# A change to a kernel

A Trainium2 kernel in raw Bass. Each change is traced through the code before it is run; then its result is given, and at the end why.

## The inputs

From the reference program:

~~~python
D_MODEL = 1024
BATCH = 1
SEQ = 512
DEPTH = 2
N_BRANCHES = 4
BRANCH_WIDTH = D_MODEL // 4
HEAD_DIM = 64
N_HEADS = BRANCH_WIDTH // HEAD_DIM
HGRN_CHUNK = 64
IDX_HEADS = 8
IDX_DIM = 32
TOPK_MAX = 256
Q_BLOCK = 128
ROPE_THETA = 10000.0
RWKV_W_LORA = 32
RWKV_A_LORA = 32
RWKV_V_LORA = 32
RWKV_G_LORA = 64
RWKV_COLS = 3 * BRANCH_WIDTH + RWKV_W_LORA + RWKV_A_LORA + RWKV_G_LORA
D_FF = 4 * D_MODEL
NORM_EPS = 1e-6
RWKV_GN_EPS = 64e-5
MASK_VALUE = -1e30
COL_SIZES = (
    BRANCH_WIDTH, BRANCH_WIDTH, BRANCH_WIDTH, BRANCH_WIDTH,
    BRANCH_WIDTH, BRANCH_WIDTH, BRANCH_WIDTH,
    IDX_HEADS * IDX_DIM, IDX_DIM, IDX_HEADS,
    RWKV_COLS,
    BRANCH_WIDTH, BRANCH_WIDTH, BRANCH_WIDTH, N_HEADS,
    N_BRANCHES * D_MODEL,
)
IN_COLS = sum(COL_SIZES)
kernel_name = 'hybrid_gated_hgrn2_dsa_rwkv7_fox'
F32 = jnp.float32
_drawn_inputs = setup_inputs
def setup_inputs(seed: int = 0) -> dict:
    key = jax.random.key(seed)
    ks = jax.random.split(key, 32)
    W = BRANCH_WIDTH
    def nrm(k, shape, scale):
        return scale * jax.random.normal(k, shape, F32)
    def gain(k, n):
        return 1.0 + nrm(k, (DEPTH, n), 0.02)
    return {
        'x': nrm(ks[0], (BATCH, SEQ, D_MODEL), 1.0),
        'norm_mix_pre': gain(ks[1], D_MODEL),
        'norm_mix_post': gain(ks[2], D_MODEL),
        'norm_mlp_pre': gain(ks[3], D_MODEL),
        'norm_mlp_post': gain(ks[4], D_MODEL),
        'w_in': nrm(ks[5], (DEPTH, D_MODEL, IN_COLS), D_MODEL ** -0.5),
        'w_branch': nrm(ks[6], (DEPTH, N_BRANCHES, W, D_MODEL), W ** -0.5),
        'w_out': nrm(ks[7], (DEPTH, D_MODEL, D_MODEL), D_MODEL ** -0.5),
        'hgrn_lb_logits': nrm(ks[8], (DEPTH, W), 1.0),
        'hgrn_norm_w': gain(ks[9], HEAD_DIM),
        'fox_f_bias': 2.0 + nrm(ks[10], (DEPTH, N_HEADS), 0.5),
        'rwkv_mu': jax.random.uniform(ks[11], (DEPTH, RWKV_COLS), F32),
        'rwkv_w0': -3.0 + nrm(ks[12], (DEPTH, W), 1.0),
        'rwkv_w2': nrm(ks[13], (DEPTH, RWKV_W_LORA, W), 0.5 * RWKV_W_LORA ** -0.5),
        'rwkv_a0': nrm(ks[14], (DEPTH, W), 0.5),
        'rwkv_a2': nrm(ks[15], (DEPTH, RWKV_A_LORA, W), RWKV_A_LORA ** -0.5),
        'rwkv_g2': nrm(ks[16], (DEPTH, RWKV_G_LORA, W), RWKV_G_LORA ** -0.5),
        'rwkv_k_k': 0.85 + nrm(ks[17], (DEPTH, W), 0.05),
        'rwkv_k_a': 1.0 + nrm(ks[18], (DEPTH, W), 0.05),
        'rwkv_r_k': nrm(ks[19], (DEPTH, N_HEADS, HEAD_DIM), 0.1),
        'rwkv_ln_w': gain(ks[20], W),
        'rwkv_ln_b': nrm(ks[21], (DEPTH, W), 0.02),
        'rwkv_v0': nrm(ks[22], (DEPTH - 1, W), 0.5),
        'rwkv_v1': nrm(ks[23], (DEPTH - 1, W, RWKV_V_LORA), W ** -0.5),
        'rwkv_v2': nrm(ks[24], (DEPTH - 1, RWKV_V_LORA, W), RWKV_V_LORA ** -0.5),
        'w_up': nrm(ks[25], (DEPTH, D_MODEL, D_FF), D_MODEL ** -0.5),
        'w_down': nrm(ks[26], (DEPTH, D_FF, D_MODEL), D_FF ** -0.5),
    }
def setup_inputs(seed=0):
    import zlib
    import numpy as np
    out = dict(_drawn_inputs(seed))
    spreads = {}
    factors = {'norm_mlp_pre': 2.72,
     'norm_mlp_post': 2.907,
     'hgrn_norm_w': 13.517,
     'rwkv_ln_w': 19.107,
     'rwkv_ln_b': 18.539,
     'norm_mix_post': 2.749,
     'fox_f_bias': 5.521,
     'rwkv_r_k': 4.058}
    for name, (base, spread) in spreads.items():
        noise = np.random.default_rng([zlib.crc32(name.encode()), seed]).standard_normal(out[name].shape)
        drawn = base * np.exp(spread * noise) if base else spread * noise
        out[name] = jnp.asarray(drawn.astype(out[name].dtype))
    for name, factor in factors.items():
        out[name] = (out[name] * factor).astype(out[name].dtype)
    return out
~~~

## The kernel

This version passes the check below. Parts that the changes do not touch are left out, as marked.

~~~python
import numpy as np
import concourse.bass as bass
from concourse import mybir
from contextlib import ExitStack
LAYERS, T, D = 2, 512, 1024
P = 128
KT = D // P
W = D // 4
HD = 64
H = W // HD
NT = T // P
FT = W // P
IH, IDIM, TOPK = 8, 32, min(256, T // 4)
DFF = 4 * D
QUARTERS = 4
EPS, GN_EPS = 1e-6, 64e-5
# ... lines 17 to 54 left out
def schedule():
    reach, taken, gated = {}, {}, {}
    at = 0
    def place(key, steps, limit):
        nonlocal at
        at = max(at, min(at + steps, END[INDEX[limit]]))
# ... lines 61 to 64 left out
        at = max(at, end)
# ... lines 66 to 85 left out
    all_of("C", ("cl", 0))
# ... lines 87 to 98 left out
    all_of("D", ("dv", 1))
# ... lines 100 to 108 left out
        "b_att": (1, 1), "c_start": 8, "c_prep": (4, 4, 4, 20), "c_mask": 3, "c_level": (1, 1), "c_out": (2, 2, 2), "c_norm": 4,
        "d_prep": 4, "d_att": (2, 2)}
REACH, TAKEN_TO, GATED_TO = schedule()
PC, _n = {}, 0
for name, n in (("pre", 8), ("post", 8), ("mpre", 8), ("mpost", 8), ("hgw", 1), ("lb0", 2), ("lb1", 2),
                ("foxb", 1), ("mu", 7), ("w0", 2), ("a0", 2), ("kk", 2), ("ka", 2), ("rk", 2), ("lnw", 2),
                ("lnb", 2), ("v0", 2), ("flag", 1)):
    PC[name] = _n
    _n += n
NPAR = _n
# ... lines 119 to 125 stand in the diff
LEVELS = [2 ** i for i in range(7)]
def constants():
    c = np.zeros((P, NCON), np.float32)
    i, j = np.arange(P)[:, None], np.arange(P)[None, :]
    put = lambda name, v: c.__setitem__((slice(None), slice(CC[name], CC[name] + v.shape[1])), v)
    put("ident", (i == j) * 1.0)
    put("ones", np.ones((P, P)))
    put("blk", (i // HD == j // HD) * 1.0)
    def rot(dim):
        half, r = dim // 2, j % dim
        return np.where((r < half) & (i == j + half), -1.0, 0.0) + np.where((r >= half) & (i == j - half), 1.0, 0.0)
    put("roth", rot(HD))
    put("roti", rot(IDIM))
    put("rep", (i == j % IDIM) * 1.0)
    put("reprot", (rot(IDIM)[:, :IDIM])[:, np.arange(P) % IDIM])
    put("cneg", np.where(j > i, NEG, 0.0))
    put("slt", (i < j) * 1.0)
    put("sle", (i <= j) * 1.0)
    put("sgt", (i > j) * 1.0)
    sel = np.zeros((P, H))
    for h in range(H):
# ... lines 147 to 152 stand in the diff
        same = i // (2 * n) == j // (2 * n)
        m[:, 0, k] = same & (i % (2 * n) < n) & (j % (2 * n) >= n)
        m[:, 1, k] = m[:, 0, k].T
    rope = np.zeros((P, 4, T), np.float32)
    for k, dim in enumerate((HD, IDIM)):
        inv = (1.0 / (np.float32(10000.0) ** (np.arange(0, dim, 2, dtype=np.float32) / np.float32(dim)))).astype(np.float32)
        ang = np.arange(T, dtype=np.float32)[None, :] * inv[:, None]
        rope[:, 2 * k] = np.tile(np.cos(ang), (2 * P // dim, 1))
        rope[:, 2 * k + 1] = np.tile(np.sin(ang), (2 * P // dim, 1))
    return c, m.reshape(P, -1), rope.reshape(P, -1)
# ... lines 163 to 165 left out
    def at(self, layer, k):
        return self.handle, layer * self.per_layer + k
    def up(self, times=1):
        self.count += times
        return self.handle, 1
def trunk_kernel(nc, x_in, wproj, wmerge, wrest, par_in, con_in, mask_in, rope_in, out):
# ... lines 172 to 174 left out
    MUL, ADD, SUB = ALU.mult, ALU.add, ALU.subtract
    ctx = ExitStack()
    with ctx:
# ... lines 178 to 180 left out
        def signal(name, per_layer):
            signals.append(Signal(ctx.enter_context(nc.semaphore(name)), name, per_layer))
            return signals[-1]
        x = sb("x", [P, KT, T])
        hn = [sb(f"hn_{n}", [P, KT, T], f32r) for n in ("hi", "lo")]
        y = [sb(f"y_{n}", [P, 2, FT, T], f32r) for n in ("hi", "lo")]
# ... lines 187 to 189 left out
        slab = sb("slab", [P, 20, FT * T])
        assert nc.sbuf_base == slab0 + 20 * FT * T * 4
        acc = slab[:, 16:20, :].rearrange("p a (t n) -> p (a t) n", n=T)
        mix = slab[:, 0:4, :].rearrange("p a (t n) -> p (a t) n", n=T)
        u = [nc.alloc_sbuf_tensor_at(f"u_{n}", [P, KT, T], f32r, offset=slab0 + (8 + 4 * i) * FT * T * 4)
# ... lines 195 to 198 left out
        tmp = sb("tmp", [P, 4, T])
        rstd = sb("rstd", [P, T])
        small = sb("small", [P, T])
# ... lines 202 to 205 left out
        v1st = sb("v1st", [P, FT, T])
        ps = [ctx.enter_context(nc.psum_tensor(f"bank{i}", [P, 512], f32)) for i in range(8)]
        def S(i, half=None):
            v = slab[:, i, :].rearrange("p (t n) -> p t n", t=FT)
            return v if half is None else v[:, half, :]
        def C(name, lo=0, hi=P, n=P):
            return con[lo:hi, CC[name]:CC[name] + n]
# ... lines 213 to 229 left out
        def half(i):
            return slab[:, i // 2, (i % 2) * T:(i % 2 + 1) * T]
# ... lines 232 to 239 left out
        cleared = ctx.enter_context(nc.semaphore("buffers_cleared"))
        carrier = ctx.enter_context(nc.semaphore("wait_carrier"))
        stored = ctx.enter_context(nc.semaphore("out_stored"))
        rope_in_ = signal("rope_loaded", 16)
        w_arrived = [ctx.enter_context(nc.semaphore(f"weights_arrived_{s}")) for s in range(2)]
        par_loaded = signal("params_loaded", 16)
        x_tiles = signal("x_updated", 2 * KT)
        X0 = KT + 1
        dense_done = signal("dense_done", MLP0 + 16 * QUARTERS)
        w_hi_done = signal("weights_hi_ready", CHUNKS)
# ... lines 250 to 260 stand in the diff
        a_prep = signal("a_gate_logit_ready", 1)
        a_ln = signal("a_log_gate_ready", 1)
        a_diff = signal("a_decay_exponents_ready", 8)
        a_exp = signal("a_decays_ready", 9)
        a_ops = signal("a_level_operands_ready", 9)
        a_sc = signal("a_scores_ready", 8 * NT)
        a_sc_used = signal("a_scores_taken", 8 * NT)
        a_tr = signal("a_keys_transposed", 4)
        a_tr_used = signal("a_keys_taken", 4)
        a_o = signal("a_outputs_ready", NT)
        a_o_used = signal("a_outputs_taken", NT)
        a_su = signal("a_state_update_ready", NT)
# ... lines 273 to 280 stand in the diff
        b_iwt = signal("b_index_weights_transposed", 1)
        b_rot = signal("b_rotated", 7)
        b_rep = signal("b_index_key_replicated", 1)
        b_rope = signal("b_rope_done", 7)
        b_ix = signal("b_index_scores_ready", IH * 3)
        b_relu = signal("b_relu_done", IH * 3)
        b_acc = signal("b_index_scores_used", IH * 3)
        b_iwc = signal("b_index_weights_copied", 1)
        at_lg = signal("logits_ready", 32)
        at_mx = signal("logits_masked", 32)
# ... lines 291 to 313 left out
        c_kkr = signal("c_key_rnorm_ready", 1)
# ... lines 315 to 325 left out
        c_xxu = signal("c_level_inverse_taken", 11 * NT)
        c_b = signal("c_rhs_ready", NT)
        c_bu = signal("c_rhs_taken", NT)
        c_u = signal("c_solution_ready", NT)
        c_uu = signal("c_solution_taken", NT)
        c_y = signal("c_outputs_ready", NT)
        c_yu = signal("c_outputs_taken", NT)
        c_s = signal("c_state_update_ready", NT)
        c_st = signal("c_state_ready", NT + 1)
        c_mean = signal("c_mean_ready", 2)
# ... lines 336 to 343 stand in the diff
        y_hi = signal("attention_hi_ready", 2 * NT)
        acc0 = signal("acc_cleared", 1)
        u_ready = signal("hidden_ready", 4 + 8 * QUARTERS)
        block = ctx.enter_context(nc.Block())
        ONCE = 16 * 2
        @block.sync
        def _(sp):
            sp.dma_start(con[:, :], con_in).then_inc(once, 16)
            NM = 2 * len(LEVELS) * P
            sp.dma_start(slab[:, 0:2, :].rearrange("p a n -> p (a n)")[:, 0:NM], mask_in).then_inc(once, 16)
# ... lines 354 to 369 left out
        def _(pe):
# ... lines 371 to 373 left out
            with pe.Fori(0, LAYERS) as L:
# ... lines 375 to 420 left out
                def norm_sum(j, m):
                    pe.wait_ge(*squared.at(L, j * KT + m + 1))
                    mm(ps[4][:, :], C("ones"), tmp[:, m % 2, :], start=m == 0, stop=m == KT - 1).then_inc(*sumsq.up())
# ... lines 424 to 426 left out
                def attention(which, q, k, v, pt):
                    base = 16 * which
                    def logits(i):
# ... lines 430 to 437 left out
                        if not last:
                            ins = mm(ps[4 + i % 2][:, b * P:n], C("ident"), C("cneg"), start=False, stop=True)
# ... lines 440 to 453 left out
                    for i in range(16):
# ... lines 455 to 460 left out
                        for j in range(i // H + 1):
                            ins = pe.transpose(ps[6][:, j * P:(j + 1) * P], S(6 + i % 4 // 2, i % 2)[:, j * P:(j + 1) * P],
                                               C("ident"))
# ... lines 464 to 492 left out
                for c in range(NT):
# ... lines 494 to 497 left out
                    for t in range(FT):
                        ins = pe.transpose(ps[4][:, t * P:(t + 1) * P], S(5)[:, t, c * P:(c + 1) * P], C("ident"))
                    ins.then_inc(*a_tr.up())
                    dense(("a_keys", c + 1))
                AT = [slab[:, 16 + c // 2, (c % 2) * T:(c % 2 + 1) * T] for c in range(NT)]
# ... lines 503 to 524 left out
                for t in range(FT):
                    mm(ps[4 + t][:, :], C("blk"), S(19, t), start=True, stop=True).then_inc(*a_ss.up())
# ... lines 527 to 530 left out
                for tt in range(NT):
                    ins = pe.transpose(ps[7][:, tt * P:(tt + 1) * P], small[:, tt * P:(tt + 1) * P], C("ident"))
                ins.then_inc(*b_iwt.up())
                for r, (src, t, con_name) in enumerate(((8, 0, "roth"), (8, 1, "roth"), (9, 0, "roth"), (9, 1, "roth"),
# ... lines 535 to 537 left out
                    mm(ps[4 + r % 2][:, :], C(con_name), S(src, t), start=True, stop=True).then_inc(*b_rot.up())
                    dense(("b_rope", r))
                mm(ps[6][:, :], C("rep", 0, IDIM), small[0:IDIM, :], start=True, stop=True).then_inc(*b_rep.up())
                pe.wait_ge(*b_rope.at(L, 5))
                mm(ps[4][:, :], C("reprot", 0, IDIM), small[0:IDIM, :], start=True, stop=True).then_inc(*b_rot.up())
# ... lines 543 to 558 left out
                dense("C")
# ... lines 560 to 579 left out
                for t in range(FT):
                    pe.wait_ge(*c_sq.at(L, t + 1))
                    mm(ps[6 + t][:, :], C("blk"), S(5, t), start=True, stop=True).then_inc(*c_ss.up())
                dense(("c_prep", 2))
                for t in range(FT):
                    pe.wait_ge(*c_vgs.at(L, 2))
                    pe.wait_ge(*c_sq.at(L, 3 + t))
                    mm(ps[4 + t][:, :], C("blk"), S(0, t), start=True, stop=True).then_inc(*c_ss.up())
# ... lines 588 to 590 left out
                for src in (8, 5, 14):
                    for half in range(2):
                        if n_tr >= 4:
                            pe.wait_ge(*c_tru.at(L, n_tr - 3))
                        for cc in range(2):
                            for t in range(FT):
                                ins = pe.transpose(ps[4 + n_tr % 4][:, cc * 256 + t * P:cc * 256 + (t + 1) * P],
                                                   S(src)[:, t, (2 * half + cc) * P:(2 * half + cc + 1) * P], C("ident"))
# ... lines 599 to 677 left out
                for t in range(FT):
                    mm(ps[4 + t][:, :], C("blk"), S(3, t), start=True, stop=True).then_inc(*c_mean.up())
                dense(("c_norm", 0))
                for t in range(FT):
# ... lines 682 to 684 left out
                    mm(ps[6 + t][:, :], C("blk"), S(5, t), start=True, stop=True).then_inc(*c_var.up())
# ... lines 686 to 690 left out
                dense("D")
# ... lines 692 to 694 left out
                for h in range(H):
                    mm(ps[4 + h][:, :], con[SM_F:SM_F + H, CC["sel"] + h:CC["sel"] + h + 1].to_broadcast([H, P]),
# ... lines 697 to 725 left out
        def _(act):
            fn = act.activation
            def link(ins, sig=act_step):
                ins.then_inc(*sig.up())
                act.wait_ge(*sig.at(L, sig.count))
# ... lines 731 to 733 left out
            with act.Fori(0, LAYERS) as L:
                def hi_part(c):
                    act.wait_ge(w_arrived[c % 2], L * (8 * CHUNKS) + 16 * (c // 2 + 1))
                    if c >= 2:
                        act.wait_ge(*dense_done.at(L, LAST_OF_CHUNK[c - 2] + 1))
                    size = CHM if DENSE[LAST_OF_CHUNK[c]][0].startswith("branch") else CH
                    fn(wsp[0][:, c % 2, 0:size], wsl[:, c % 2, 0:size], ACT.Copy).then_inc(*w_hi_done.up())
                def copy(o_, scale=1.0):
                    return lambda b_: fn(o_, b_, ACT.Copy, scale=scale)
# ... lines 743 to 745 left out
                def forget(i):
                    def go(b_):
                        fn(S(2, i), b_, ACT.Sigmoid)
                        return fn(S(1, i), b_, ACT.Sigmoid, scale=-1.0)
# ... lines 750 to 762 left out
                def take(place_):
                    while place[0] < MLP0:
# ... lines 765 to 782 left out
                            ins = fn(mix[:, i, :], b_, ACT.Copy)
                        else:
                            ins = to_sbuf[name](i)(b_)
                        ins.then_inc(*act_took.up())
                        if gate:
                            act.wait_ge(*dense_done.at(L, d + 2))
                        if CHUNK_OF[d] + 2 < MLP_CHUNK0:
                            hi_part(CHUNK_OF[d] + 2)
                        place[0] = d + 1 + gate
                def norm_hi(j):
# ... lines 793 to 802 stand in the diff
                        b = i // H
                        act.wait_ge(*at_tr.at(L, base + i + 1))
                        fn(S(pt + i % 4 // 2, i % 2)[:, 0:(b + 1) * P], ps[6][:, 0:(b + 1) * P], ACT.Copy)\
                            .then_inc(*at_pt.up())
                        take(("bd"[which] + "_att", i, 1))
                    for i in range(16):
                        b, h = divmod(i, H)
                        n = (b + 1) * P
                        buf = S(6 + i % 4 // 2, i % 2)
                        act.wait_ge(*at_mx.at(L, base + i + 1))
                        fn(buf[:, 0:n], buf[:, 0:n], ACT.Exp, scale=-1.0, bias=col[:, 1, i % 4:i % 4 + 1],
# ... lines 814 to 821 left out
                    act.wait_ge(*at_pv.at(L, which * NT + b + 1))
                    if b == 0 and which:
                        act.wait_ge(*dense_done.at(L, INDEX[("branch1", KT - 1)] + 1))
                    fn(y[0][:, 1, :, b * P:(b + 1) * P], ps[7][:, b % 2 * 256:b % 2 * 256 + 256].rearrange("p (t n) -> p t n", t=FT),
                       ACT.Copy).then_inc(*y_hi.up())
                for m in range(KT):
                    act.wait_ge(*x_tiles.at(L, m + 2))
                    if m >= 2:
                        act.wait_ge(*sumsq.at(L, m - 1))
                    fn(tmp[:, m % 2, :], x[:, m, :], ACT.Square).then_inc(*squared.up())
# ... lines 832 to 841 stand in the diff
                act.wait_ge(*a_prep.at(L, 1))
                fn(S(2), S(2), ACT.Ln).then_inc(*a_ln.up())
                E = slab[:, 5, :]
                take(("a_level", 0))
                for lv in range(1, 8):
                    act.wait_ge(*a_diff.at(L, lv))
                    fn(E, E, ACT.Exp).then_inc(*a_exp.up())
                    take(("a_level", lv))
                act.wait_ge(*a_diff.at(L, 8))
                fn(slab[:, 6, :], slab[:, 2, :], ACT.Exp).then_inc(*a_exp.up())
                fn(slab[:, 5, :], slab[:, 5, :], ACT.Exp).then_inc(*a_exp.up())
                kh_ = slab[:, 7, :].rearrange("p (c n) -> p c n", c=NT)
                for c in range(NT):
                    act.wait_ge(*a_tr.at(L, c + 1))
                    fn(kh_[:, c, :], ps[4][:, 0:256], ACT.Copy).then_inc(*a_tr_used.up())
                    take(("a_keys", c + 1))
                for c in range(NT):
                    act.wait_ge(*a_o.at(L, c + 1))
                    fn(S(18)[:, :, c * P:(c + 1) * P], ps[5][:, 0:256].rearrange("p (t n) -> p t n", t=FT), ACT.Copy)\
                        .then_inc(*a_o_used.up())
                    take(("a_chunk", c))
                act.wait_ge(*a_o_used.at(L, NT))
# ... lines 864 to 872 stand in the diff
                rope_in_.count += 16
                take(("b_rope", 0))
                act.wait_ge(*b_iwt.at(L, 1))
                fn(iw[:, :, :], ps[7][:, :].rearrange("p (t n) -> p t n", t=NT)[:, :, SM_IW:SM_IW + IH], ACT.Copy,
                   scale=1.0 / 16.0).then_inc(*b_iwc.up())
                for r in range(1, 7):
                    take(("b_rope", r))
                n_ix = 0
                for b in range(1, NT):
# ... lines 882 to 891 left out
                take("C")
# ... lines 893 to 895 left out
                for i_ in range(4):
                    t = i_ % 2
                    act.wait_ge(*c_lw.at(L, i_ + 1))
                    if i_ < 2:
                        ins = fn(S(2, t), ps[4 + i_ % 4][:, :], ACT.Sigmoid, bias=pcol("w0", t))
                    else:
                        ins = fn(S(3, t), ps[4 + i_ % 4][:, :], ACT.Sigmoid, bias=pcol("a0", t))
                    ins.then_inc(*c_sg.up())
                take(("c_prep", 0))
                act.wait_ge(*c_vh.at(L, 1))
                fn(S(11, 0)[0:32, :], ps[6][0:32, :], ACT.Copy).then_inc(*c_vhc.up())
                take(("c_prep", 1))
                for t in range(FT):
                    act.wait_ge(*c_vg.at(L, t + 1))
# ... lines 910 to 917 stand in the diff
                fn(slab[:, 7, :], slab[:, 2, :], ACT.Exp)
                fn(col[:, 3, :], col[:, 4, :], ACT.Exp).then_inc(*c_exd.up())
                take(("c_prep", 3))
                tmf = [slab[:, i, :] for i in (1, 2, 4)]
                for n_tr in range(6):
                    act.wait_ge(*c_tr.at(L, n_tr + 1))
                    fn(tmf[n_tr // 2][:, (n_tr % 2) * T:(n_tr % 2 + 1) * T], ps[4 + n_tr % 4][:, :], ACT.Copy)\
                        .then_inc(*c_tru.up())
                X_, XT_, R_ = c_halves[4:7]
# ... lines 927 to 940 left out
                    act.wait_ge(*c_u.at(L, c + 1))
                    fn(R_[:, 256:512], ps[5][:, 0:256], ACT.Copy).then_inc(*c_uu.up())
                    take(("c_out", c, 1))
                    act.wait_ge(*c_y.at(L, c + 1))
                    fn(S(3)[:, :, c * P:(c + 1) * P], ps[6][:, 0:256].rearrange("p (t n) -> p t n", t=FT), ACT.Copy)\
                        .then_inc(*c_yu.up())
                    take(("c_out", c, 2))
                take(("c_norm", 0))
                act.wait_ge(*c_cen.at(L, 1))
# ... lines 950 to 958 stand in the diff
                link(fn(s5, s5, ACT.Exp, scale=-1.0))
                fn(s5, s5, ACT.Ln, bias=C("ones", SM_F, SM_F + H, 1)).then_inc(*d_ln.up())
                take(("d_prep", 0))
                for h in range(H):
                    act.wait_ge(*d_bc.at(L, h + 1))
                    fn(S(14 + h // 2, h % 2), ps[4 + h][:, :], ACT.Copy).then_inc(*d_bcu.up())
# ... lines 965 to 977 stand in the diff
                        c = MLP_CHUNK0 + j
                        act.wait_ge(w_arrived[c % 2], L * (8 * CHUNKS) + q * 128 + 16 * (c // 2 + 1))
                        act.wait_ge(*dense_done.at(L, q * 16 + (MLP0 + j - 1)))
                        fn(wsp[0][:, j % 2, 0:CH], wsl[:, j % 2, 0:CH], ACT.Copy).then_inc(*w_hi_done.up(QUARTERS))
                        if 2 <= j < 10:
                            m = j - 2
                            act.wait_ge(*u_ready.at(L, q * KT + m + 1))
                            fn(tmp[:, m % 4, :], ps[m % 4][:, :], ACT.Relu).then_inc(*act_took.up(QUARTERS))
                for m in range(KT):
                    act.wait_ge(*dve_took.at(L, DVE0 + 8 * 3 + m + 1))
# ... lines 988 to 994 stand in the diff
            pool.wait_ge(once, ONCE)
            pool.sem_inc(w_split.handle, 2)
            with pool.Fori(0, LAYERS) as L:
                def carry_wait():
                    pool.sem_inc(carrier, 1)
                def lo_part(c):
                    pool.wait_ge(*w_hi_done.at(L, c + 1))
                    size = CHM if DENSE[LAST_OF_CHUNK[c]][0].startswith("branch") else CH
                    raw, (hi, lo) = wsl[:, c % 2, 0:size], (w[:, c % 2, 0:size] for w in wsp)
                    pool.tensor_tensor(lo, raw, hi.bitcast(f32), SUB).then_inc(*w_split.up())
                for c in range(MLP_CHUNK0):
                    lo_part(c)
                    for d in range(MLP0):
                        if DENSE[d][0].startswith("branch") and CHUNK_OF[d] == c - 2:
# ... lines 1009 to 1014 left out
                            else:
                                pool.tensor_tensor(acc[:, m, :], acc[:, m, :], tmp[:, 2 + i_ % 2, :], ADD)\
# ... lines 1017 to 1029 left out
        def _(dve):
            tt, ts, stt = dve.tensor_tensor, dve.tensor_scalar, dve.scalar_tensor_tensor
            def link(ins, sig=dve_step):
                ins.then_inc(*sig.up())
                dve.wait_ge(*sig.at(L, sig.count))
            dve.wait_ge(once, ONCE)
            dve.wait_ge(x_loaded, 16)
            dve.wait_ge(cleared, 1)
            NM = 2 * len(LEVELS) * P
            dve.tensor_copy(msk[:, :], slab[:, 0:2, :].rearrange("p a n -> p (a n)")[:, 0:NM]).then_inc(masks_ready, 1)
            dve.wait_ge(masks_ready, 1)
            dve.sem_inc(x_tiles.handle, X0)
            with dve.Fori(0, LAYERS) as L:
# ... lines 1043 to 1049 stand in the diff
                            dve.wait_ge(*h_ready.at(L, n_ - 1))
                        stt(tmp[:, 2 + m % 2, :], x[:, m, :], pcol(gain, m), rstd[:, :], MUL, MUL).then_inc(*h_raw.up())
                        if m:
                            norm_lo(n_ - 1)
                    norm_lo(n_)
                def norm_lo(n_):
                    m = n_ % KT
# ... lines 1057 to 1063 stand in the diff
                        tt(x[:, m, :], x[:, m, :], src[:, m, :], ADD).then_inc(*x_tiles.up())
                    for m in range(KT):
                        stt(src[:, m, :], src[:, m, :], pcol(gain, m), rstd[:, :], MUL, MUL).then_inc(*dve_step.up())
                        if m:
                            add(m - 1)
                    add(KT - 1)
                def split(src, hi, lo, sig):
                    link(dve.tensor_copy(hi, src))
                    tt(lo, src, hi.bitcast(f32), SUB).then_inc(*sig.up())
                place = [0]
# ... lines 1074 to 1099 left out
                link(tt(col[:, 5, 2:4], col[:, 7, 0:2], col[:, 7, 2:4], ADD))
                link(dve.reciprocal(col[:, 5, 4:6], col[:, 5, 2:4]))
                link(stt(lb[:, 0, :], col[:, 7, 2:4], pcol("flag"), col[:, 5, 4:6], MUL, MUL))
                link(ts(lb[:, 1, :], lb[:, 0, :], -1.0, 1.0, MUL, ADD))
                dve.wait_ge(*act_took.at(L, TAKEN_BY["act"][INDEX[("ag", 1)]]))
                for t in range(FT):
                    ins = ts(S(1, t), S(1, t), lb[:, 1, t:t + 1], None, MUL)
                ins.then_inc(*a_ops.up())
                for t in range(FT):
                    ins = ts(S(2, t), S(2, t), lb[:, 1, t:t + 1], lb[:, 0, t:t + 1], MUL, ADD)
                link(ins)
                ts(slab[:, 2, :], slab[:, 2, :], 2.0 ** -63, None, ALU.max).then_inc(*a_prep.up())
# ... lines 1112 to 1114 left out
                for t in range(FT):
                    carry_wait()
                    link(dve.tensor_tensor_scan(S(2, t), con[:, CC["seg"]:CC["seg"] + T], S(2, t), 0.0, MUL, ADD))
                b_, E, q_, k_ = (slab[:, i, :] for i in (2, 5, 0, 1))
                AT = [slab[:, 16 + c // 2, (c % 2) * T:(c % 2 + 1) * T] for c in range(NT)]
                def exponents(n):
                    bb, ee = blocks(b_, n), blocks(E, n)
                    nb = FT * T // (2 * n)
# ... lines 1123 to 1125 left out
                for lv in range(8):
                    if lv < 7:
                        n = LEVELS[lv]
                    for c in range(NT):
                        dve.wait_ge(*a_sc.at(L, lv * NT + c + 1))
                        if lv == 0:
                            tt(heads(AT[c]), heads(ps[4 + c][:, :]), over_heads(C("ident")), MUL).then_inc(*a_sc_used.up())
# ... lines 1133 to 1144 left out
                bc = b_.rearrange("p (b n) -> p b n", n=P)
                tt(slab[:, 5, :].rearrange("p (b n) -> p b n", n=P), bc[:, :, P - 1:P].to_broadcast([P, FT * NT, P]), bc, SUB)\
                    .then_inc(*a_diff.up())
                dve.wait_ge(*a_exp.at(L, 9))
                link(dve.tensor_copy(col[:, 3, :], slab[:, 6, :].rearrange("p (b n) -> p b n", n=P)[:, :, P - 1]))
                tt(slab[:, 6, :], slab[:, 6, :], q_, MUL)
                tt(slab[:, 5, :], slab[:, 5, :], k_, MUL).then_inc(*a_ops.up())
                for c in range(NT):
                    dve.wait_ge(*a_su.at(L, c + 1))
                    for t in range(FT):
# ... lines 1155 to 1165 stand in the diff
                gated("B")
                dve.wait_ge(*act_took.at(L, TAKEN_BY["act"][INDEX[("bv", 1)]]))
                dve.wait_ge(*rope_in_.at(L, 16))
                r_ = 0
                for src, cs in ((S(8), 0), (S(9), 0), (S(11), 1)):
                    for t in range(FT):
                        dve.wait_ge(*b_rot.at(L, r_ + 1))
                        link(tt(S(2, 0), ps[4 + r_ % 2][:, :], S(cs, 1), MUL))
                        link(tt(src[:, t, :], src[:, t, :], S(cs, 0), MUL))
                        link(tt(src[:, t, :], src[:, t, :], S(2, 0), ADD), b_rope)
# ... lines 1176 to 1181 left out
                link(tt(S(2, 1), S(2, 1), S(2, 0), ADD), b_rope)
# ... lines 1183 to 1186 left out
                for b in range(1, NT):
                    n = (b + 1) * P
                    sc = scores(b)
                    for j in range(IH):
                        dve.wait_ge(*b_relu.at(L, n_ix + 1))
                        r9 = S(3, n_ix % 2)[:, 0:n]
                        if j == 0:
                            ins = ts(sc, r9, iw[:, b, j:j + 1], None, MUL)
                        else:
                            ins = stt(sc, r9, iw[:, b, j:j + 1], sc, MUL, ADD)
# ... lines 1197 to 1199 left out
                    link(tt(sc[:, b * P:n], sc[:, b * P:n], C("cneg"), ADD))
# ... lines 1201 to 1214 left out
                for b in range(1, NT):
                    n = (b + 1) * P
                    sc = scores(b)
                    ins = ts(sc, sc, -2e38, NEG, ALU.is_gt, MUL)
                link(ins)
                def softmax(which, bias):
# ... lines 1221 to 1226 left out
                    def probs(i):
# ... lines 1228 to 1230 left out
                        link(dve.reciprocal(col[:, 6, i % 4:i % 4 + 1], col[:, 2, i % 4:i % 4 + 1]))
                        ts(buf, buf, col[:, 6, i % 4:i % 4 + 1], None, MUL).then_inc(*at_p.up())
                    for i in range(16):
# ... lines 1234 to 1240 left out
                        dve.tensor_tensor_reduce(out=buf, in0=ps[4 + i % 2][:, 0:n], in1=bias(b, h, n), scale=-HD ** -0.5,
                                                 scalar=3e38, op0=ADD, op1=ALU.min, accum_out=col[:, 1, i % 4:i % 4 + 1])\
# ... lines 1243 to 1251 left out
                softmax(0, lambda b, h, n: C("cneg") if b == 0 else scores(b))
                gated("C")
                dve.wait_ge(*act_took.at(L, TAKEN_BY["act"][INDEX[("cl", 0)]]))
                for i, (s_, n_) in ((3, (15, 1)), (1, (13, 2)), (2, (14, 2)), (0, (12, 2))):
                    src = S(s_)[:, 0:n_, :]
                    dd = S(0)[:, 0:n_, :]
                    tt(dd[:, :, 1:T], src[:, :, 0:T - 1], src[:, :, 1:T], SUB)
                    link(ts(dd[:, :, 0:1], src[:, :, 0:1], -1.0, None, MUL))
                    for t in range(n_):
                        ins = stt(src[:, t, :], dd[:, t, :], pcol("mu", 2 * i + t), src[:, t, :], MUL, ADD)
                    link(ins, c_mix if i in (3, 2) else dve_step)
                for t in range(FT):
                    ins = ts(S(4, t), S(13, t), pcol("kk", t), None, MUL)
# ... lines 1265 to 1269 left out
                link(ts(slab[:, 2, :], slab[:, 2, :], -float(np.exp(-0.5)), None, MUL))
                for t in range(FT):
                    carry_wait()
                    link(dve.tensor_tensor_scan(S(1, t), con[:, CC["seg"]:CC["seg"] + T], S(2, t), 0.0, MUL, ADD))
                link(ts(slab[:, 0, :], slab[:, 3, :], -1.0, None, ADD))
                for t in range(FT):
                    ins = ts(S(0, t), S(0, t), pcol("ka", t), 1.0, MUL, ADD)
# ... lines 1277 to 1284 left out
                link(tt(slab[:, 14, :], slab[:, 14, :], slab[:, 7, :], ADD))
                dve.tensor_copy(v1st[:, :, :].rearrange("p t n -> p (t n)"), slab[:, 14, :])
                dve.wait_ge(*c_ss.at(L, 2))
                for t in range(FT):
                    ins = ts(S(5, t), ps[6 + t][:, :], 1e-24, None, ALU.max)
# ... lines 1290 to 1294 left out
                fac4 = col[:, 4, :].rearrange("p (t c) -> p t c", t=FT)
                dve.tensor_copy(mid, cc[:, :, P // 2 - 1])
                link(dve.tensor_copy(end, cc[:, :, P - 1]))
                link(tt(cc, cc, mid[:, :, None].to_broadcast([P, FT * NT, P]), SUB))
                tt(slab[:, 2, :], slab[:, 1, :], slab[:, 2, :], SUB)
                link(tt(col[:, 4, :], end, mid, SUB))
                link(tt(fac4[:, :, 0:NT - 1], fac4[:, :, 0:NT - 1], mid4[:, :, 1:NT], ADD), c_ex)
                gated(("c_prep", 2))
                dve.wait_ge(*c_ss.at(L, 4))
# ... lines 1304 to 1309 stand in the diff
                tt(slab[:, 6, :], slab[:, 6, :], slab[:, 12, :], MUL)
                stt(slab[:, 7, :], slab[:, 7, :], -1.0, slab[:, 4, :], MUL, MUL)
                link(tt(slab[:, 5, :], slab[:, 8, :], slab[:, 3, :], MUL))
                link(tt(slab[:, 8, :], slab[:, 8, :], slab[:, 13, :], MUL), c_til)
                link(dve.memset(st[:, :, :], 0.0), c_st)
                gated(("c_prep", 3))
                LTm, MTm, RBm, RKm, X_, XT_, R_, *PPs = c_halves
                dve.wait_ge(*c_tru.at(L, 6))
                link(dve.tensor_copy(heads(PPs[1]), over_heads(C("ident"))))
                for c in range(NT):
# ... lines 1320 to 1323 left out
                    dve.tensor_copy(heads(X_), over_heads(C("ident")))
                    link(dve.tensor_copy(heads(XT_), over_heads(C("ident"))))
                    for i in range(6):
                        dve.wait_ge(*c_m.at(L, 6 * c + i + 1))
                        if i < 4:
                            pair = c_pairs[i // 2].rearrange("p (m t two n) -> p m t two n", m=2, two=2, n=P)
                            mask = C("slt" if i < 2 else "sle")[:, None, None, :].to_broadcast([P, 2, FT, P])
# ... lines 1331 to 1341 left out
                    for lv in range(1, 7):
# ... lines 1343 to 1348 left out
                        link(dve.tensor_copy(heads(PPs[(lv + 1) % 2]), over_heads(C("ident"))))
                        gated(("c_level", c, lv, 1))
                    gated(("c_out", c, 1))
                    dve.wait_ge(*c_s.at(L, c + 1))
                    for t in range(FT):
                        ins = tt(st[:, t, :], st[:, t, :], ps[7][:, t * HD:(t + 1) * HD], ADD)
                    link(ins)
                    for t in range(FT):
                        ins = ts(st[:, t, :], st[:, t, :], col[:, 3, t * NT + c:t * NT + c + 1], None, MUL)
                    link(ins, c_st)
                    gated(("c_out", c, 2))
                dve.wait_ge(*c_mean.at(L, 2))
# ... lines 1361 to 1371 stand in the diff
                link(ins)
                link(tt(slab[:, 3, :], slab[:, 3, :], slab[:, 0, :], ADD))
                dve.wait_ge(*c_g.at(L, 2))
                for t in range(FT):
                    ins = tt(S(3, t), ps[4 + t][:, :], S(3, t), MUL)
                link(ins)
                gated("D")
                dve.wait_ge(*dense_done.at(L, INDEX[("branch0", KT - 1)] + 1))
                split(S(3), y[0][:, 0, :, :], y[1][:, 0, :, :], y_ready)
                f_, t5, c5 = small[SM_F:SM_F + H, :], S(13, 0)[SM_F:SM_F + H, :], S(13, 1)[SM_F:SM_F + H, :]
                link(ts(f_, f_, pcol("foxb", 0, SM_F, SM_F + H), None, ADD))
                stt(t5, f_, -1.0, f_, MUL, ALU.max).then_inc(*d_abs.up())
                link(ts(f_, f_, 0.0, None, ALU.min))
# ... lines 1385 to 1387 left out
                dve.tensor_tensor_scan(c5, C("ones", SM_F, SM_F + H, P)[:, 0:1].to_broadcast([H, T]), t5, 0.0, MUL, ADD)\
# ... lines 1389 to 1399 left out
                with dve.Fori(0, QUARTERS) as q:
                    for m in range(KT):
                        r_ = tmp[:, m % 4, :]
                        dve.wait_ge(*act_took.at(L, q * KT + (ACT0 + m + 1)))
                        def chained(ins, sig=dve_step):
                            per_quarter = 8 * 2 if sig is dve_step else 8
# ... lines 1406 to 1411 left out
                    for m in range(KT):
                        dve.wait_ge(*dense_done.at(L, q * 16 + (MLP0 + 8 + m + 1)))
                        tt(acc[:, m, :], acc[:, m, :], ps[m % 4][:, :], ADD).then_inc(*dve_took.up(QUARTERS))
                dve_step.count += 3 * 16
# ... lines 1416 to 1418 left out
def pack_weights(inputs):
    w_in, w_branch = np.asarray(inputs["w_in"]), np.asarray(inputs["w_branch"])
    w_out, w_up, w_down = (np.asarray(inputs[n]) for n in ("w_out", "w_up", "w_down"))
# ... lines 1422 to 1424 left out
    for l in range(LAYERS):
        wl = w_in[l]
        small = np.zeros((D, P), np.float32)
# ... lines 1428 to 1434 left out
        for n in range(4):
            for i in range(KT):
                cs = slice(P * i, P * (i + 1))
                merge.append(np.concatenate([chunk(wl[:, GATE + n * D:][:, cs]), chunk(w_branch[l, n][:, cs])], axis=1))
        rest += [chunk(w_out[l][:, P * i:P * (i + 1)]) for i in range(KT)]
        for q in range(QUARTERS):
            rest += [chunk(w_up[l][:, D * q + P * i:D * q + P * (i + 1)]) for i in range(KT)]
            rest += [chunk(w_down[l][D * q:D * (q + 1), P * i:P * (i + 1)]) for i in range(KT)]
    return np.stack(proj), np.stack(merge), np.stack(rest)
def pack_params(inputs):
    par = np.zeros((LAYERS, P, PAR), np.float32)
    a = {k: np.asarray(v) for k, v in inputs.items()}
    for l in range(LAYERS):
        g = max(l - 1, 0)
        def put(name, v):
            v = v.reshape(-1, P).T
            par[l, :, PC[name]:PC[name] + v.shape[1]] = v
        for name, key in (("pre", "norm_mix_pre"), ("post", "norm_mix_post"), ("mpre", "norm_mlp_pre"),
# ... lines 1453 to 1455 left out
            put(name, a[key][l])
        put("v0", a["rwkv_v0"][g])
        put("hgw", np.concatenate([a["hgrn_norm_w"][l]] * 2))
        put("lb0", a["hgrn_lb_logits"][0])
        put("lb1", a["hgrn_lb_logits"][1])
# ... lines 1461 to 1468 left out
def kernel(**inputs):
# ... lines 1470 to 1474 left out
    x = np.asarray(inputs["x"])[0].T.reshape(KT, P, T).transpose(1, 0, 2).reshape(P, KT * T)
    arrays = {"x_in": x, "wproj": proj, "wmerge": merge, "wrest": rest, "params": pack_params(inputs),
              "tables": con, "masks": msk, "rope": rope}
    arrays = {k: np.ascontiguousarray(v) for k, v in arrays.items()}
    args = [nc.dram_tensor(k, v.shape, mybir.dt.from_np(v.dtype), kind="ExternalInput").ap() for k, v in arrays.items()]
    args.append(nc.dram_tensor("out", (P, KT * T), mybir.dt.float32, kind="ExternalOutput").ap())
# ... lines 1481 to 1483 left out
    return got.reshape(P, KT, T).transpose(1, 0, 2).reshape(D, T).T.reshape(1, T, D)
~~~

## The check

Each version is built for the chip and then run in the instruction-level simulator with its race detector on. The run must end, and the outputs must be finite and agree with the reference within bounds. A version can fail by a data race, a semaphore race, a deadlock, NaN or inf, wrong values, a read of memory that it has not written, or a refusal by the build. The simulator fills memory that was never written with NaN and refuses most reads of bytes that still belong to an earlier tile.

## Change 1, to the kernel above

~~~diff
--- before.py
+++ after.py
@@ -119,7 +119,7 @@
 PAR = NPAR + 256 + 64 + 256
 CC, _n = {}, 0
 for name, n in (("ident", P), ("ones", P), ("blk", P), ("roth", P), ("roti", P), ("rep", P), ("reprot", P),
-                ("cneg", P), ("slt", P), ("sle", P), ("sgt", P), ("sel", H), ("seg", T), ("eps", 1)):
+                ("cneg", P), ("slt", P), ("sle", P), ("sgt", P), ("sel", H), ("seg", T), ("eps", 1), ("gneps", 1)):
     CC[name] = _n
     _n += n
 NCON = _n
@@ -147,6 +147,7 @@
         sel[SM_F + h, h] = 8.0
     put("sel", sel)
     put("eps", np.full((P, 1), EPS))
+    put("gneps", np.full((P, 1), GN_EPS))
     put("seg", np.broadcast_to((np.arange(T) % P != 0) * 1.0, (P, T)))
     m = np.zeros((P, 2, len(LEVELS), P), np.float32)
     for k, n in enumerate(LEVELS):
@@ -250,11 +251,11 @@
         w_split = signal("weights_split", CHUNKS)
         act_took = signal("act_took_dense", ACT0 + 8 * QUARTERS)
         dve_took = signal("dve_took_dense", DVE0 + 8 * QUARTERS)
-        dve_step = signal("dve_step", 245)
-        act_step = signal("act_step", 8)
+        dve_step = signal("dve_step", 252)
+        act_step = signal("act_step", 1)
         squared = signal("squared", 4 * KT)
         sumsq = signal("sum_of_squares", 4 * KT)
-        rstd_done = signal("rstd_by_exp", 4)
+        std_ready = signal("deviation_ready", 4)
         h_raw = signal("h_ready", 2 * KT)
         h_hi = signal("h_hi_ready", 2 * KT)
         h_ready = signal("h_split", 2 * KT)
@@ -273,8 +274,7 @@
         a_st = signal("a_state_ready", NT + 1)
         a_sq = signal("a_squared", 2)
         a_ss = signal("a_sum_ready", 2)
-        a_var = signal("a_var_ready", 1)
-        a_r = signal("a_rstd_ready", 1)
+        a_r = signal("a_deviation_ready", 2)
         y_ready = signal("y_ready", 2)
         lb_in = signal("bound_logits_ready", 1)
         lb_exp = signal("bound_exps_ready", 1)
@@ -336,8 +336,7 @@
         c_cen = signal("c_centred", 1)
         c_csq = signal("c_centred_squared", 2)
         c_var = signal("c_variance_sum_ready", 2)
-        c_vv = signal("c_variance_ready", 1)
-        c_rr = signal("c_rstd_ready", 1)
+        c_rr = signal("c_deviation_ready", 2)
         merged = signal("merged_ready", 4 * KT)
         product = dve_took
         m_split = signal("merged_split", KT)
@@ -793,10 +792,11 @@
                     for m in range(KT):
                         act.wait_ge(*h_raw.at(L, j * KT + m + 1))
                         fn(hn[0][:, m, :], tmp[:, 2 + m % 2, :], ACT.Copy).then_inc(*h_hi.up())
-                def norm_rstd(j):
+                        if j == 0 and m == 2:
+                            hi_part(1)
+                def norm_std(j):
                     act.wait_ge(*sumsq.at(L, (j + 1) * KT))
-                    link(fn(rstd[:, :], ps[4][:, :], ACT.Ln, scale=1.0 / D, bias=C("eps", n=1)))
-                    fn(rstd[:, :], rstd[:, :], ACT.Exp, scale=-0.5).then_inc(*rstd_done.up())
+                    fn(rstd[:, :], ps[4][:, :], ACT.Sqrt, scale=1.0 / D, bias=C("eps", n=1)).then_inc(*std_ready.up())
                 def attention(which, pt):
                     base = 16 * which
                     def transposed(i):
@@ -832,10 +832,9 @@
                 act.wait_ge(*x_tiles.at(L, X0))
                 act.dma_start(par[:, :], par_in[bass.ds(L, 1)].rearrange("a p n -> (a p) n")).then_inc(par_loaded.handle, 16)
                 par_loaded.count += 16
-                norm_rstd(0)
+                norm_std(0)
                 hi_part(0)
                 norm_hi(0)
-                hi_part(1)
                 act.wait_ge(*lb_in.at(L, 1))
                 fn(col[:, 7, 0:4], col[:, 6, 0:4], ACT.Exp).then_inc(*lb_exp.up())
                 take("A")
@@ -864,9 +863,9 @@
                 for t in range(FT):
                     fn(S(19, t), S(18, t), ACT.Square).then_inc(*a_sq.up())
                 take(("a_norm", 0))
-                act.wait_ge(*a_var.at(L, 1))
-                link(fn(slab[:, 0, :], slab[:, 0, :], ACT.Ln))
-                fn(slab[:, 0, :], slab[:, 0, :], ACT.Exp, scale=-0.5).then_inc(*a_r.up())
+                for t in range(FT):
+                    act.wait_ge(*a_ss.at(L, t + 1))
+                    fn(S(0, t), ps[4 + t][:, :], ACT.Sqrt, scale=1.0 / HD, bias=C("eps", n=1)).then_inc(*a_r.up())
                 take("B")
                 act.wait_ge(*y_ready.at(L, 1))
                 act.dma_start(slab[:, 0:2, :].rearrange("p a n -> p (a n)"), rope_in).then_inc(rope_in_.handle, 16)
@@ -910,8 +909,7 @@
                     fn(S(6, t), ps[4 + t][:, :], ACT.Sigmoid, bias=pcol("v0", t)).then_inc(*c_vgs.up())
                 take(("c_prep", 2))
                 act.wait_ge(*c_kkv.at(L, 1))
-                link(fn(slab[:, 5, :], slab[:, 5, :], ACT.Ln))
-                fn(slab[:, 5, :], slab[:, 5, :], ACT.Exp, scale=-0.5).then_inc(*c_kkr.up())
+                fn(slab[:, 5, :], slab[:, 5, :], ACT.Sqrt).then_inc(*c_kkr.up())
                 act.wait_ge(*c_ex.at(L, 1))
                 fn(slab[:, 6, :], slab[:, 1, :], ACT.Exp)
                 fn(slab[:, 8, :], slab[:, 1, :], ACT.Exp, scale=-1.0)
@@ -950,9 +948,9 @@
                 for t in range(FT):
                     fn(S(5, t), S(3, t), ACT.Square).then_inc(*c_csq.up())
                 take(("c_norm", 1))
-                act.wait_ge(*c_vv.at(L, 1))
-                link(fn(slab[:, 5, :], slab[:, 5, :], ACT.Ln))
-                fn(slab[:, 5, :], slab[:, 5, :], ACT.Exp, scale=-0.5).then_inc(*c_rr.up())
+                for t in range(FT):
+                    act.wait_ge(*c_var.at(L, t + 1))
+                    fn(S(5, t), ps[6 + t][:, :], ACT.Sqrt, scale=1.0 / HD, bias=C("gneps", n=1)).then_inc(*c_rr.up())
                 take("D")
                 act.wait_ge(*d_abs.at(L, 1))
                 s5 = S(13, 0)[SM_F:SM_F + H, :]
@@ -965,13 +963,13 @@
                 take(("d_prep", 1))
                 attention(1, 8)
                 take("rest")
-                norm_rstd(1)
+                norm_std(1)
                 for m in range(KT):
                     act.wait_ge(*x_tiles.at(L, X0 + m + 1))
                     if m >= 2:
                         act.wait_ge(*sumsq.at(L, 2 * KT + m - 1))
                     fn(tmp[:, m % 2, :], x[:, m, :], ACT.Square).then_inc(*squared.up())
-                norm_rstd(2)
+                norm_std(2)
                 norm_hi(1)
                 with act.Fori(0, QUARTERS) as q:
                     for j in range(16):
@@ -988,7 +986,7 @@
                     if m >= 2:
                         act.wait_ge(*sumsq.at(L, 3 * KT + m - 1))
                     fn(tmp[:, m % 2, :], acc[:, m, :], ACT.Square).then_inc(*squared.up())
-                norm_rstd(3)
+                norm_std(3)
         @block.gpsimd
         def _(pool):
             pool.memset(v1st[:, :, :], 0.0).then_inc(cleared, 1)
@@ -1043,7 +1041,8 @@
                 def carry_wait():
                     dve.sem_inc(carrier, 1)
                 def norm_h(j, gain):
-                    dve.wait_ge(*rstd_done.at(L, j + 1))
+                    dve.wait_ge(*std_ready.at(L, j + 1))
+                    link(dve.reciprocal(rstd[:, :], rstd[:, :]))
                     for m in range(KT):
                         n_ = j // 2 * KT + m
                         if m >= 2:
@@ -1057,7 +1056,8 @@
                     dve.wait_ge(*h_hi.at(L, n_ + 1))
                     tt(hn[1][:, m, :], tmp[:, 2 + m % 2, :], hn[0][:, m, :].bitcast(f32), SUB).then_inc(*h_ready.up())
                 def residual(j, src, gain):
-                    dve.wait_ge(*rstd_done.at(L, j + 1))
+                    dve.wait_ge(*std_ready.at(L, j + 1))
+                    link(dve.reciprocal(rstd[:, :], rstd[:, :]))
                     base = dve_step.count
                     def add(m):
                         dve.wait_ge(*dve_step.at(L, base + m + 1))
@@ -1155,11 +1155,8 @@
                         ins = stt(st[:, t, :], st[:, t, :], col[:, 3, t * NT + c:t * NT + c + 1],
                                   ps[6][:, t * HD:(t + 1) * HD], MUL, ADD)
                     link(ins, a_st)
-                dve.wait_ge(*a_ss.at(L, 2))
-                for t in range(FT):
-                    ins = ts(S(0, t), ps[4 + t][:, :], 1.0 / HD, EPS, MUL, ADD)
-                ins.then_inc(*a_var.up())
-                dve.wait_ge(*a_r.at(L, 1))
+                dve.wait_ge(*a_r.at(L, 2))
+                link(dve.reciprocal(slab[:, 0, :], slab[:, 0, :]))
                 link(tt(slab[:, 18, :], slab[:, 18, :], slab[:, 0, :], MUL))
                 link(stt(slab[:, 18, :], slab[:, 18, :], pcol("hgw"), slab[:, 3, :], MUL, MUL))
                 split(S(18), y[0][:, 0, :, :], y[1][:, 0, :, :], y_ready)
@@ -1304,6 +1301,7 @@
                 for t in range(FT):
                     tt(S(0, t), ps[4 + t][:, :], S(14, t), MUL)
                 dve.wait_ge(*c_kkr.at(L, 1))
+                link(dve.reciprocal(slab[:, 5, :], slab[:, 5, :]))
                 dve.wait_ge(*c_exd.at(L, 1))
                 link(tt(slab[:, 4, :], slab[:, 4, :], slab[:, 5, :], MUL))
                 link(tt(slab[:, 3, :], slab[:, 3, :], slab[:, 4, :], MUL))
@@ -1361,11 +1359,8 @@
                 for t in range(FT):
                     ins = stt(S(3, t), ps[4 + t][:, :], -1.0 / HD, S(3, t), MUL, ADD)
                 link(ins, c_cen)
-                dve.wait_ge(*c_var.at(L, 2))
-                for t in range(FT):
-                    ins = ts(S(5, t), ps[6 + t][:, :], 1.0 / HD, GN_EPS, MUL, ADD)
-                ins.then_inc(*c_vv.up())
-                dve.wait_ge(*c_rr.at(L, 1))
+                dve.wait_ge(*c_rr.at(L, 2))
+                link(dve.reciprocal(slab[:, 5, :], slab[:, 5, :]))
                 link(tt(slab[:, 3, :], slab[:, 3, :], slab[:, 5, :], MUL))
                 for t in range(FT):
                     ins = ts(S(3, t), S(3, t), pcol("lnw", t), pcol("lnb", t), MUL, ADD)
~~~

### Trace

1. The hunks in order.
   - New table column `gneps`, one more column in `NCON`, filled with `GN_EPS`.
   - `dve_step` goes from 245 to 252 and `act_step` from 8 to 1. `rstd_done` becomes `std_ready` (4). `a_var` and `c_vv` go. `a_r` and `c_rr` become 2 per layer.
   - `norm_hi(0)` runs `hi_part(1)` after m == 2; the later call goes.
   - `norm_std` is one Sqrt from `ps[4]` into `rstd`.
   - Branch A: ACT Sqrt from `ps[4+t]` into `S(0, t)`.
   - Branch C key norm: Sqrt in place on slab 5. Branch C group norm: Sqrt from `ps[6+t]` into `S(5, t)`.
   - DVE: reciprocals in `norm_h`, `residual`, and the A, C key and C group norms; the waits on `a_ss` and `c_var` go.

2. Counts. Added DVE links: `norm_h` and `residual` cover j = 0 to 3, one each (4), plus branch A, the C key norm and the C group norm. That is 7, and 245 + 7 = 252. Removed ACT links: four `norm_rstd` calls, branch A, the C key norm and the C group norm, again 7. 8 - 7 = 1, the link of the Exp on `s5`. `std_ready` rises 4 times; `a_r` and `c_rr` rise once per t, so 2. Layer 1 waits for `std_ready` at 4 + j + 1. All agree.

3. `residual` takes `base = dve_step.count`. Does the new link shift it? The link stands above that line, so `base` includes it. `add(m)` waits for base + m + 1, the stt of tile m. The adds raise `x_tiles`, not `dve_step`, so the numbering holds.

4. Constants. `put("gneps", ...)` uses `CC["gneps"]`, which now exists. Columns: 11*128 + 4 + 512 + 1 = 1925, now 1926, or 7704 bytes per partition. `C("gneps", n=1)` is a [128, 1] fp32 bias in `con`, loaded by the same transfer as `eps`, which the earlier version already used as an ACT bias.

5. Space. Printed tensors in bytes: x 16384, hn 32768, y 16384, slab 81920, tmp 8192, rstd 2048, small 2048, v1st 4096. The mask table is 1792, `con` 7704 and the parameters 638*4 = 2552: together 175888. The weight buffers and several small tensors are declared on left-out lines, so a total cannot be formed; the growth is 4 bytes.

6. `rstd`. ACT writes it in `norm_std`, and DVE then overwrites it in place. Can ACT's next write meet a DVE read?
   - `norm_std(2)` waits for `sumsq` at 3*KT. Those sums need squares of x tiles raised by `x_tiles`, and the add of tile 7 waits for the stt of tile 7, the last reader of `rstd`.
   - `norm_std(1)` follows branch work that needs all `h_ready` tiles from `norm_h(0)`.
   - `norm_std(0)` of layer 1 waits for `x_tiles` after `residual(3)`.
   - The reciprocal waits for `std_ready`, and `link` waits for its own completion before the stt reads. The Trainium skill's VectorE page says its DRAIN does not make a same-engine read-after-write safe; the link's semaphore supplies that.

7. Branch A, `S(0, t)`. Formerly DVE wrote it; now ACT does. Who last read slab 0?
   - DVE's `tt(slab[:, 6, :], slab[:, 6, :], q_, MUL)` stands before the tt that raises `a_ops` to 9. PE needs those operands for `a_o`. ACT copies S(18) after `a_o`, squares it into S(19), and PE sums S(19) before `a_ss`.
   - PE's own score reads of slab 0 precede `a_ss` in its order.
   - ACT's wait at t + 1 therefore follows every reader.

   DVE waits for `a_r` at 2, so both halves exist before the reciprocal over `slab[:, 0, :]`. The rope transfer into `slab[:, 0:2, :]` waits for `y_ready`, raised after DVE's last read of slab 0.

8. Banks in branch A. At t = 0 ACT reads `ps[4]` while PE may write `ps[5]`: different banks, so no collision. The next writers are the rotations, `mm(ps[4 + r % 2][:, :]...)`, whose waits are partly left out. Their operand S(8) is a B projection, which ACT takes before the Sqrts on its queue. The PSUM page gives ScalarE a strict FIFO queue, and the kernel already lets one increment cover earlier ACT instructions, as at `c_exd`. PE's wait for `y_ready` before the rotations, which DVE raises after `a_r` at 2, covers the bank reads.

9. Removed DVE wait on `a_ss`. DVE next overwrites `slab[:, 18, :]`, which ACT squared. Is that read finished? The Squares stand before both Sqrts on ACT, and `a_ss` itself required `a_sq`. `a_r` at 2 covers it.

10. C key norm. DVE clamps at 1e-24 and raises `c_kkv`; ACT's Sqrt gives at least 1e-12, so the reciprocal is at most 1e12 and finite. ACT's next instructions write slabs 6, 8 and 7, not 5. The reciprocal waits for `c_kkr`, and its link precedes the product into slab 4. The old Ln to Exp link is not needed, since one instruction remains.

11. C group norm. ACT writes `S(5, t)` after `c_var` at t + 1, which is PE's completed read of `S(5, t)`. At t = 0 it reads `ps[6]` while PE may write `ps[7]`. The next writers of banks 6 and 7 are D's broadcasts for h = 2 and 3. They need the result that ACT raises with `d_ln`, later on ACT's queue. DVE overwrites slab 3 after `c_rr` at 2, behind ACT's Square reads of S(3).

12. `hi_part(1)` after m == 2. Can it block the remaining five copies for ever? It waits for `w_arrived[1]` at L*8*CHUNKS + 16; with c = 1 there is no `dense_done` wait. SP's waits are left out. The pool's initial `sem_inc(w_split.handle, 2)` suggests both slots start free, and nothing printed makes chunk 1's arrival depend on this layer's later h tiles. In layer 1 `norm_std(0)` already follows PE's sums, hence its last use of the slot. The order hi 0, hi 1 is kept, so the pool's waits for c + 1 hold.

13. Values. 1/sqrt(s/n + eps) equals the old exp(-0.5 ln(...)): `1.0 / D` with EPS, `1.0 / HD` with EPS, `1.0 / HD` with GN_EPS. ScalarE may read PSUM and VectorE reciprocals work on SBUF, so each operand is legal. The ScalarE page gives Sqrt an approximate spline measured at up to 58 ULP, about 7e-6 relative, no looser than the measured Exp.

14. Weighing. No fault was followed to a failure. The riskiest new access is ACT's write of `S(0, t)` together with its read of `ps[4+t]`; the `a_ss` wait and PE's later wait for `y_ready` close it. The left-out SP and PE waits remain a small residue. The forecast is a pass.

Verdict before the run: it passes the check (chance of passing: 88 in 100).

### Result

The version passed the check.

## Why change 1 passed

A near version failed with a data race:

~~~text
RaceCondition: Single-core race (core 0)
READ(rstd) without proper synchronization with prior op WRITE(rstd) which is DVE instruction #789, but this READ is only synchronized with DVE instructions through #788.
Prior Instruction I-11566 : DVE Reciprocal wait:S[deviation_ready]>=R[DVE_tmp_11563] out=[dt.float32@rstd_set:[[512, 128], [1, 512]]] in=[dt.float32@rstd_set:[[512, 128], [1, 512]]]  update:S[dve_step]++1
[cut]
~~~

From that version to this one:

~~~diff
--- before.py
+++ after.py
@@ -252,6 +252,6 @@
         act_took = signal("act_took_dense", ACT0 + 8 * QUARTERS)
         dve_took = signal("dve_took_dense", DVE0 + 8 * QUARTERS)
-        dve_step = signal("dve_step", 245)
-        act_step = signal("act_step", 8)
+        dve_step = signal("dve_step", 252)
+        act_step = signal("act_step", 1)
         squared = signal("squared", 4 * KT)
         sumsq = signal("sum_of_squares", 4 * KT)
~~~

The place most easily broken is the declared number of `dve_step` increments per layer. `at` returns `layer * self.per_layer + k`, so in layer 1 every `link` waits for `per_layer` plus its own count. That is right only if layer 0 really raised the semaphore `per_layer` times.

The change adds seven DVE links, all reciprocals: four in `norm_h` and `residual`, one in branch A, one for the C key norm and one for the C group norm. `signal("dve_step", 252)` states the new total, 245 + 7.

The near version keeps 245. Layer 0 still raises 252, so each layer 1 link on `dve_step` waits for a value seven too low and can pass before its own instruction has finished. The message fits: the Reciprocal on `rstd`, which updates `dve_step`, is DVE instruction #789, and the later READ is synchronized only through #788. The part of the message shown names neither the layer nor the reader; layer 1 and the `stt` with `rstd[:, :]` are likely.

The deciding rule comes from the code's `at`. The Trainium skill's VectorE page adds that the DRAIN does not make a same-engine read-after-write safe, so that wait is needed.

The near version also keeps `act_step` at 8, which would make layer 1's one ACT link wait for 9 when only 2 increments come. The failure reported for it is the race, so no hang from that is shown.

On a chip. No chip run of this version is shown, and a pass in the simulator leaves that open.

The trace in hindsight. The forecast was right. Step 2 decided it: seven DVE links added give 252, and seven ACT links removed leave 1. The near run shows that the first of these constants matters; step 6 named the `rstd` link that fails without it. Step 2 did not say what a wrong constant does through `at`.

Step 8 rested on partly left-out PE waits, step 9 on PE's left-out `a_sq` wait, step 11 on left-out lines between the group norm and D's broadcasts, and step 12 on SP's left-out waits. The pass settles the doubt about `hi_part(1)` and those bank orders for the simulator only. Step 5's full total stays unformed, but the build accepted the space.

To carry over. When a change adds or removes increments inside a loop whose waits are computed as layer times a declared per-layer count, recount that constant for each semaphore. A constant too low lets later iterations' waits pass early, here as a same-engine read after write on `rstd`.
